# A change to a kernel

A Trainium2 kernel in raw Bass. Each change is traced through the code before it is run; then its result is given, and at the end why.

## The inputs

From the reference program:

~~~python
D_MODEL = 1024
BATCH = 1
SEQ = 256
DEPTH = 2
N_BRANCH = 4
HEAD_DIM = 64
BRANCH_WIDTH = D_MODEL // N_BRANCH
N_HEADS = BRANCH_WIDTH // HEAD_DIM
NORM_EPS = 1e-6
RW_DECAY_LORA = 64
RW_AAA_LORA = 64
RW_GATE_LORA = 128
RW_DECAY_SCALE = 0.606531
RW_LN_EPS = 64e-5
SB_BLOCK = 128
RET_CHUNK = 128
RET_GN_EPS = 1e-5
ROPE_BASE = 10000.0
CONV_WIDTH = 31
CONV_LN_EPS = 1e-5
D_FF = 2816
N_EXPERTS = 8
TOP_K = 2
D_FF_EXPERT = 1408
MOE_BLOCK = 256
RW_IN = 3 * BRANCH_WIDTH + RW_DECAY_LORA + RW_AAA_LORA + RW_GATE_LORA
SB_IN = 3 * BRANCH_WIDTH
RET_IN = 4 * BRANCH_WIDTH
CONV_IN = 2 * BRANCH_WIDTH
N_IN = RW_IN + SB_IN + RET_IN + CONV_IN
MIX_SPLITS = [RW_IN, RW_IN + SB_IN, RW_IN + SB_IN + RET_IN]
RW_SPLITS = [BRANCH_WIDTH, 2 * BRANCH_WIDTH, 3 * BRANCH_WIDTH,
             3 * BRANCH_WIDTH + RW_DECAY_LORA, 3 * BRANCH_WIDTH + RW_DECAY_LORA + RW_AAA_LORA]
RMS_EPS = 1e-6
ROPE_THETA = 500000.0
SSD_HEAD_DIM = 64
SSD_D_INNER = D_MODEL
SSD_GROUPS = 4
def setup_inputs(seed=0):
    out = dict(first_inputs(seed))
    for name, value in second_inputs(seed + 1).items():
        if name != "x":
            out[name + "_2"] = value
    return out
def setup_inputs(seed=0):
    import zlib
    import numpy as np
    out = dict(_drawn_inputs(seed))
    spreads = {}
    factors = {'rw_k_k': 3.319,
     'rw_ln_b': 8.0,
     'sb_q_norm': 2.706,
     'conv_b': 6.321,
     'conv_ln_b': 8.0,
     'even_conv_b_2': 6.727,
     'even_q_norm_2': 8.0,
     'even_k_norm_2': 8.0,
     'odd_norm_w_2': 6.285,
     'odd_q_norm_2': 8.0,
     'odd_k_norm_2': 8.0}
    for name, (base, spread) in spreads.items():
        noise = np.random.default_rng([zlib.crc32(name.encode()), seed]).standard_normal(out[name].shape)
        drawn = base * np.exp(spread * noise) if base else spread * noise
        out[name] = jnp.asarray(drawn.astype(out[name].dtype))
    for name, factor in factors.items():
        out[name] = (out[name] * factor).astype(out[name].dtype)
    return out
~~~

## The kernel

This version passes the check below. Parts that the changes do not touch are left out, as marked.

~~~python
import concourse.bass as bass
from concourse import mybir
from contextlib import ExitStack
from collections import namedtuple
import numpy as np
F = mybir.dt.float32
U32 = mybir.dt.uint32
I32 = mybir.dt.int32
R = mybir.dt.float32r
ALU = mybir.AluOpType
ACT = mybir.ActivationFunctionType
AX = mybir.AxisListType
T = 256
# ... lines 14 to 53 left out
    for key, half, width in (("pr", 32, 64), ("pp", 8, 16)):
# ... lines 55 to 70 left out
    put("cp", np.tile(c, (2, 1)))
    put("sp", np.tile(s, (2, 1)))
    put("cpe", np.tile(c[:, PLACE], (2, 1)))
    put("spe", np.tile(s[:, PLACE], (2, 1)))
# ... lines 75 to 127 left out
MUL, ADD, SUB, MAX, MIN = ALU.mult, ALU.add, ALU.subtract, ALU.max, ALU.min
# ... lines 129 to 143 left out
SETS = (2, 2, 2, 1, 1, 1, 1, 1)
GROUPS = ((0,), (1,), (2,), (3, 4), (5, 6), (7,))
CHUNKS = ((0, 512), (512, 512), (1024, 384))
HALVES = (slice(0, 64), slice(64, 128))
def loads(w):
# ... lines 149 to 171 left out
    def up(name, w1, w3, j, nt):
        for k, W in ((1, w1), (3, w3)):
            piece(f"{name}.{k}", j, W[:, 256 * j:min(256 * j + 256, 128 * nt)])
# ... lines 175 to 183 left out
    def expert_up(p, ch):
        c0, width = CHUNKS[ch]
# ... lines 186 to 217 left out
    def up(self, engine, *name):
        self.count[engine] += 1
        if name:
            assert name not in self.table, name
            self.table[name] = engine, self.count[engine]
        return self.sems[engine], 1
    def on(self, *name):
        engine, value = ("PE", 1) if self.known is None else self.known[name]
        return self.sems[engine], value
    def now(self, engine):
        return self.sems[engine], self.count[engine]
class Rehearsal:
    def then_inc(self, sem, n):
        return self
    def wait_ge(self, sem, n):
        return self
# ... lines 234 to 237 left out
def build(nc, w, shapes, cst, par, xT, outT):
    ctx = ExitStack()
    with ctx:
# ... lines 241 to 259 left out
        LOADS, li = loads({k: np.broadcast_to(np.float32(0), n) for k, n in shapes.items()})
# ... lines 261 to 264 left out
        warm, first_half, c0_in, par_in, c1_in, c2_in, lora_in, out_done = (
            sem(k) for k in ("warm_zeros", "first_half_landed", "c0_landed", "par_landed", "c1_landed", "c2_landed", "lora_landed", "out_landed"))
        sems = {"PE": sem("tensor_done"), "V": sem("vector_done"), "A": sem("scalar_done"), "G": sem("gpsimd_done")}
        counts = [Counts(sems)]
        def up(engine, *name):
            return counts[0].up(engine, *name)
        def on(*name):
            return counts[0].on(*name)
        def now(engine):
            return counts[0].now(engine)
# ... lines 275 to 291 left out
        def c(k, p=128, p0=0):
            g, o, n = where[k]
            return CT[g][p0:p0 + p, o:o + n]
        def pc(k, j=0, p0=0, p1=128):
            o, n = poff[k]
            return P_[p0:p1, o + j:o + j + 1]
# ... lines 298 to 303 left out
        ident = c("id")
# ... lines 305 to 312 left out
        def mm(e, out, l, r, start):
            return e.matmul(out, l, r, start=start, stop=True, skip_group_check=True)
# ... lines 315 to 323 left out
        def stt(e, out, a, s, b, o0, o1):
            return e.scalar_tensor_tensor(out=out, in0=a, scalar=s, in1=b, op0=o0, op1=o1)
        def ts(e, out, a, s1, s2, o0, o1=None):
            return e.tensor_scalar(out, a, s1, None, o0) if o1 is None else e.tensor_scalar(out, a, s1, s2, o0, o1)
        def tanh2(e, out, x, bias=0.0):
            return e.activation(out, x, ACT.Tanh, bias=bias, scale=0.5)
        def copy(e, out, x, scale=1.0):
            return e.activation(out, x, ACT.Copy, scale=scale)
        def exp(e, out, x, **k):
            return e.activation(out, x, ACT.Exp, **k)
        def root(e, x, y, a):
            ts(e, y.bitcast(I32), x.bitcast(I32), -0.5, 1595932665.0, MUL, ADD).then_inc(*up("V"))
# ... lines 336 to 338 left out
            e.tensor_tensor(a, a, x, MUL).then_inc(*up("V"))
# ... lines 340 to 344 left out
            e.tensor_tensor(a, a, x, MUL).then_inc(*up("V"))
# ... lines 346 to 349 left out
        def sums(e, cols_, tiles):
# ... lines 351 to 354 left out
        def spread(e, b, rs, js):
            for q, j in enumerate(js):
                for i in range(2):
                    for h in range(2):
                        last = mm(e, b[64 * h:64 * h + 64, T * q + 128 * i:T * q + 128 * i + 128],
                                  rs[:, i, j, h:h + 1].broadcast_to([128, 64]), ident, True)
# ... lines 361 to 384 left out
                round_part(e, i, q)
        def round_part(e, i, q):
            z, to = in_halves(i, q, (parts_of(i)[0], raw_of(i)))
            copy(e, to[0], to[1]).then_inc(*up("A", z % "hi", i))
        def pool_free(e):
            if now("G")[1]:
# ... lines 391 to 397 stand in the diff
            for q in range(2 if i in HALVED else 1):
                rest_part(e, i, q, engine)
        def rest_part(e, i, q, engine):
            hi, lo = parts_of(i)
            z, (l_, r_, h_) = in_halves(i, q, (lo, raw_of(i), hi))
            e.wait_ge(*on(z % "hi", i))
# ... lines 404 to 409 left out
        def rests(e, i):
            for j in range(0 if i == 0 else i + AHEAD, min(i + AHEAD + 1, len(LOADS))):
                if j not in pool_pieces and j not in late_pieces:
                    rest_piece(e, j, "V")
# ... lines 414 to 443 left out
            e.tensor_tensor(SQ[:, 0:2, :], SQ[:, 0:2, :], SQ[:, 2 * j:2 * j + 2, :], ADD).then_inc(*up("V", "joined", n, j))
# ... lines 445 to 461 left out
        def norm_pe(e, n):
# ... lines 463 to 466 left out
            last.then_inc(*up("PE", "norm wide", n))
        def begin_pe(e, n, pieces, between=None):
# ... lines 469 to 490 left out
        def gain_act(e, n, j):
# ... lines 492 to 495 left out
            for k in (2 * j, 2 * j + 1):
                copy(e, H[0][:, k, :], X[:, k, :], scale=pc(NORM_KEY[n], k)).then_inc(*(up("A", "gained hi", n, j) if k % 2 else up("A")))
        def gain_dve(e, n, j):
            e.wait_ge(*on("gained hi", n, j))
            for k in (2 * j, 2 * j + 1):
                stt(e, H[1][:, k, :], X[:, k, :], pc(NORM_KEY[n], k), H[0][:, k, :].bitcast(F), MUL, SUB).then_inc(
                    *(up("V", "gained lo", n, j) if k % 2 else up("V")))
        def wide_act(e, n):
            e.wait_ge(*on("norm wide", n))
            copy(e, WIDE, NORM_BANK[n][:, 0:T]).then_inc(*up("A", "wide", n))
        def widened(e, n, i, out, b):
            e.wait_ge(*on("used", i))
            e.wait_ge(*on("wide", n))
            return e.tensor_tensor(out, two(b), WIDE.unsqueeze(1).broadcast_to([128, 2, T]), MUL)
        def norm_factor(e, n):
            x, r, a = (z[:, 0:2] for z in rt2)
            e.wait_ge(*on("squares", n, 3))
            ts(e, x, NORM_BANK[n][:, 0:129:128], 1.0 / DM, EPS, MUL, ADD).then_inc(*up("V"))
            e.wait_ge(*now("V"))
            root(e, x, r, a).then_inc(*up("V", "norm root", n))
        def norm_dve(e, n, tmp):
            e.wait_ge(*on("wide", n))
            for j in range(8):
                stt(e, tmp[:, j, :], X[:, j, :], pc(NORM_KEY[n], j), WIDE, MUL, MUL).then_inc(*up("V", "normed", n, j))
# ... lines 520 to 522 left out
        def norm_rest(e, n, tmp, k):
            e.wait_ge(*on("H hi", n, k))
            e.tensor_tensor(H[1][:, k:k + 2, :], tmp[:, k:k + 2, :], H[0][:, k:k + 2, :].bitcast(F), SUB).then_inc(*up("V", "H lo", n, k))
# ... lines 526 to 541 left out
        ar = Arena(0)
# ... lines 543 to 545 left out
        own = ar.at
# ... lines 547 to 594 left out
        def bulk_pe(e, l):
            def one(name, j, u):
# ... lines 597 to 601 left out
                column_tile(e, p, bank_of(u), H, 1).then_inc(*up("PE", "used", p))
# ... lines 603 to 718 left out
                e.tensor_tensor(BP[i][1], BV[i], BP[i][0].bitcast(F), SUB).then_inc(*up("V", "branch lo", l, i))
# ... lines 720 to 749 left out
                e.tensor_tensor(Mo, Mo, v, ADD).then_inc(*up("V", "merged", l, n))
# ... lines 751 to 788 left out
        def stick_dve(e, l):
# ... lines 790 to 806 left out
            for h in range(4):
                u, w_ = s_u[h % 2], s_w[h % 2]
# ... lines 809 to 820 left out
        def stick_act(e, l):
# ... lines 822 to 826 left out
            for h in range(4):
                u, w_ = s_u[h % 2], s_w[h % 2]
# ... lines 829 to 906 left out
            e.tensor_tensor(d, y, y, MUL).then_inc(*up("V", "heads squares", *key))
# ... lines 908 to 915 left out
            e.tensor_tensor(y, y, two(b), MUL).then_inc(*up("V"))
# ... lines 917 to 924 left out
            e.tensor_tensor(c_up[:, :, 30:286], acc, d, MUL).then_inc(*up("V"))
# ... lines 926 to 930 left out
                    e.wait_ge(sems["V"], now("V")[1] - 1)
# ... lines 932 to 938 left out
            e.tensor_tensor(d, acc, acc, MUL).then_inc(*up("V", "conv squares", l))
# ... lines 940 to 947 left out
            e.tensor_tensor(acc, acc, b[:, 0:T].unsqueeze(1).broadcast_to([128, 2, T]), MUL).then_inc(*up("V"))
# ... lines 949 to 964 left out
                e.tensor_tensor(s_, r_tm, r_t2, ADD).then_inc(*up("V", "rotated", l, i))
# ... lines 966 to 972 left out
                e.tensor_tensor(u[:, 0:256], b2[:, 0:256], dk, MUL).then_inc(*up("V"))
                e.tensor_tensor(u[:, 256:384], b2[:, 256:384], dk[:, 0:128], MUL).then_inc(*up("V", "ret masked", l, h))
# ... lines 975 to 1189 left out
            e.tensor_tensor(rd[:, 6:8, :], pz[:, 6:8, 0:T], pz[:, 6:8, 1:T + 1], SUB).then_inc(*up("V"))
# ... lines 1191 to 1196 left out
            e.tensor_tensor(rd[:, 0:6, :], pz[:, 0:6, 0:T], pz[:, 0:6, 1:T + 1], SUB).then_inc(*up("V"))
# ... lines 1198 to 1216 left out
            e.tensor_tensor(rtmp, kk, kk, MUL).then_inc(*up("V", "kk squares", l))
            e.wait_ge(*on("Pi", l))
            e.tensor_tensor(cum, cum, sig, SUB).then_inc(*up("V", "decay before", l))
# ... lines 1220 to 1229 left out
            e.tensor_tensor(k, k, rtmp, MUL).then_inc(*up("V"))
# ... lines 1231 to 1233 left out
            e.tensor_tensor(kk, kk, two(b6), MUL).then_inc(*up("V"))
            e.wait_ge(*now("V"))
            e.tensor_tensor(be, kk, aa, MUL).then_inc(*up("V"))
            e.wait_ge(*now("V"))
            e.tensor_tensor(be, be, Pi, MUL).then_inc(*up("V", "beta", l))
            e.tensor_tensor(ka, k, Pi, MUL).then_inc(*up("V", "kappa", l))
# ... lines 1240 to 1244 left out
                e.tensor_tensor(AR[:, i, :, 0, :], ch(kk)[:, i], ch(Pm)[:, i], MUL).then_inc(*up("V"))
                e.tensor_tensor(AR[:, i, :, 1, :], ch(r)[:, i], ch(Pp)[:, i], MUL).then_inc(*up("V", "AR", l, i))
            yield
            e.wait_ge(*on("bonus sums", l))
            e.tensor_tensor(bon, two(b7), v, MUL).then_inc(*up("V", "bon", l))
# ... lines 1250 to 1262 left out
                    e.tensor_copy(Ym8[HALVES[q]], eye).then_inc(*up("V"))
                    e.tensor_copy(Xm[HALVES[q]], eye).then_inc(*(up("V", "eye", l) if q else up("V")))
# ... lines 1265 to 1271 left out
                    e.tensor_tensor(Am, m3(Gm)[:, :, 0:64], msk, MUL).then_inc(*up("V", "level mask", l, lv + 1))
                e.wait_ge(*on("X product", l, lv))
                e.tensor_tensor(Xm, Xm, eight(bx), SUB).then_inc(*up("V"))
                e.wait_ge(*on("Y product", l, lv))
                e.tensor_tensor(Ym8, Ym8, eight(by), SUB).then_inc(*up("V", "Y", l, lv))
# ... lines 1277 to 1283 left out
                    e.tensor_tensor(W, W, b6[hs, 0:256], SUB).then_inc(*up("V", "W", l, q))
# ... lines 1285 to 1290 left out
                        e.tensor_tensor(St, St, ps, ADD).then_inc(*up("V"))
# ... lines 1292 to 1302 left out
            e.tensor_tensor(cum, cum, bon, ADD).then_inc(*up("V"))
            e.wait_ge(*now("V"))
            e.tensor_tensor(cum, cum, gg, MUL).then_inc(*up("V", "branch", l, 0))
# ... lines 1306 to 1315 left out
            e.tensor_tensor(Am, m3(Gm)[:, :, 0:64], msk, MUL).then_inc(*up("G", "level mask", l, 0))
# ... lines 1317 to 1486 left out
        def down_pe(e, name, part, j, nt, first, banks=B[4:8]):
# ... lines 1488 to 1551 left out
            e.tensor_tensor(hid[1][:, 2 * j:2 * j + m, :], v, hid[0][:, 2 * j:2 * j + m, :].bitcast(F), SUB).then_inc(*up("V", "hid lo", name, j))
        def add_X(e, n, j, value, ready):
            e.wait_ge(*ready)
            e.tensor_tensor(X[:, 2 * j:2 * j + 2, :], X[:, 2 * j:2 * j + 2, :], value, ADD).then_inc(*up("V", "added", n, j))
# ... lines 1556 to 1613 left out
        GROUP_OF = {p: g for g, ps in enumerate(GROUPS) for p in ps}
# ... lines 1615 to 1690 left out
            e.tensor_copy(m_lg, B[5][:, 0:16].rearrange("p (i e) -> p i e", i=2)).then_inc(*up("V"))
# ... lines 1692 to 1698 left out
            e.tensor_copy(m_fx, m_idx).then_inc(*up("V"))
# ... lines 1700 to 1704 left out
            e.tensor_tensor(m_sel, m_s1, m_s2, ADD).then_inc(*up("V", "selected"))
            norm_factor(e, 3)
            e.tensor_tensor(m_gs[:, :, 0:1], m_mx[:, :, 1:2], m_mx[:, :, 0:1], SUB).then_inc(*up("V"))
            e.wait_ge(*now("V"))
            e.tensor_tensor(m_gs[:, :, 0:1], m_gs[:, :, 0:1], rt2[1][:, 0:2].unsqueeze(2), MUL).then_inc(*up("V", "logit gap"))
# ... lines 1710 to 1712 left out
            e.tensor_tensor(m_v, B[5][:, 16:32].rearrange("p (i e) -> p i e", i=2), m_sel, MUL).then_inc(*up("V"))
# ... lines 1714 to 1718 left out
            e.tensor_reduce(m_q, m_which, AX.X, ADD).then_inc(*up("V"))
# ... lines 1720 to 1725 left out
            e.tensor_reduce(m_who, m_ids, AX.X, ADD).then_inc(*up("V"))
            e.wait_ge(*now("V"))
            e.tensor_copy(m_int, m_who).then_inc(*up("V", "experts known"))
            by_turn(e, m_v, m_vp)
        def by_turn(e, src, dst):
            wide = m_which.unsqueeze(1).broadcast_to([128, 2, 8, 8])
            e.tensor_tensor(m_prod, src.unsqueeze(2).broadcast_to([128, 2, 8, 8]), wide, MUL).then_inc(*up("V"))
            e.wait_ge(*now("V"))
            e.tensor_reduce(dst, m_prod, AX.X, ADD).then_inc(*up("V"))
# ... lines 1735 to 1741 left out
            e.tensor_tensor(m_gs[:, :, 2:3], m_gs[:, :, 0:1], m_gs[:, :, 1:2], MUL).then_inc(*up("V"))
# ... lines 1743 to 1750 left out
        def places_dve(e, g):
# ... lines 1752 to 1755 left out
            for blk in range(2):
                for n, p in enumerate(GROUPS[g]):
                    w_ = 128 * SETS[p]
# ... lines 1759 to 1820 left out
        def turn_hidden_dve(e, p, ch, s, b):
            m = CHUNKS[ch][1] // 128
            e.wait_ge(*on("hid hi", p, ch, s))
            if (p, s) in PACKED:
                part = m_hid[s][0][:, 4 * ch:4 * ch + m, :]
# ... lines 1826 to 1843 left out
        def expert_up_pe(e, p, ch, k, h):
            i = li["xu", (p, ch, k, h)]
            wv, width, g = wts(i), CHUNKS[ch][1], GROUP_OF[p]
# ... lines 1847 to 1916 left out
        def moe_act(e):
# ... lines 1918 to 1929 left out
            for p in range(9):
                jobs = turn_jobs(p)
                for i in range(18):
                    piece = turn_piece(p, i)
                    if piece is not None:
# ... lines 1935 to 1939 left out
                        if piece[0] == "xu":
                            _, ch, k, h = piece[1]
                            for s in range(SETS[p] if h else 0):
                                t, width = unit[p, ch, s], CHUNKS[ch][1]
# ... lines 1944 to 1959 left out
                        else:
                            n, half, j = piece[1]
                            for s in range(SETS[n] if j == 2 else 0):
                                e.wait_ge(*on(*down_done(n, half, s)))
                                copy(e, m_y[s][0][:, 512 * half:512 * half + 512], down_bank(n, half, s)[:, :]).then_inc(
# ... lines 1965 to 1978 left out
        def packed_dve(e, p, ch, k, s):
            t, width = unit[p, ch, s], CHUNKS[ch][1]
            v = m_vb[t % 2][0:64, 0:width]
            if k == 1:
                e.wait_ge(*on("gate low", t))
                e.tensor_tensor(gate_sum[:, 0:width], B[t % 2][0:64, 0:width], gate_low[:, 0:width], ADD).then_inc(*up("V", "gate sum", t))
                e.wait_ge(*on("half tanh", t))
                e.wait_ge(*on("gate sum", t))
                stt(e, v, v, 1.0, gate_sum[:, 0:width], ADD, MUL).then_inc(*up("V", "gate out", t))
                return
            e.wait_ge(*on("up low", t))
            e.tensor_tensor(up_sum[:, 0:width], B[2 + t % 2][0:64, 0:width], up_low[:, 0:width], ADD).then_inc(*up("V"))
            e.wait_ge(*now("V"))
            e.wait_ge(*on("gate out", t))
            if ch == 0:
                e.wait_ge(*on("PT", p, s))
            stt(e, v, v, m_gh[0:64, 2 * p + s:2 * p + s + 1], up_sum[:, 0:width], MUL, MUL).then_inc(*up("V", "hidden", t))
        def moe_dve(e):
# ... lines 1997 to 2009 left out
            for p in range(9):
# ... lines 2011 to 2013 left out
                for i in range(18):
                    piece = turn_piece(p, i)
                    if piece is not None:
                        if (p, i) != (8, 9):
                            rests(e, li[piece])
                        if piece[0] == "xu":
                            _, ch, k, h = piece[1]
                            for s in range(SETS[p] if h else 0):
                                t, width = unit[p, ch, s], CHUNKS[ch][1]
# ... lines 2023 to 2026 left out
                                if k == 1:
                                    e.wait_ge(*on("half tanh", t))
                                    stt(e, v, v, 1.0, B[t % 2][:, 0:width], ADD, MUL).then_inc(*up("V", "gate out", t))
                                else:
                                    e.wait_ge(*on(*up_done(p, ch, 3, s)))
                                    e.wait_ge(*on("gate out", t))
                                    if ch == 0:
                                        e.wait_ge(*on("PT", p, s))
                                    stt(e, v, v, m_gh[:, 2 * p + s:2 * p + s + 1], B[2 + t % 2][:, 0:width], MUL, MUL).then_inc(*up("V", "hidden", t))
# ... lines 2036 to 2053 left out
        def moe_pool(e):
            for p in range(8):
                for half in range(2):
                    rest_piece(e, li["xd", (p, half, 2)], "G")
        def qk_evac(e, i, u, b, raw, sq, f0, placed):
            rounds(e, i)
            e.wait_ge(*on("used", i))
            for q in range(2):
                dst, src = raw[:, f0 + q, :], two(b)[:, q, :]
                if placed:
                    dst, src = dst.rearrange("p (a m) -> p m a", a=4), src.rearrange("p (m a) -> p m a", a=4)
                copy(e, dst, src).then_inc(*(up("A", "raw", i) if q else up("A")))
            if u >= 2:
                e.wait_ge(*on("head sums", i - 2))
            e.wait_ge(*on("raw", i))
            e.activation(sq[u % 2], raw[:, f0:f0 + 2, :], ACT.Square).then_inc(*up("A", "out", i))
        def qk_sums(e, i, n, f0, sq):
# ... lines 2071 to 2074 left out
            last.then_inc(*up("PE", "head sums", i))
        def qk_factors(e, i, n, name):
            r, x, a = (z[:, 0:4 * n] for z in (rt_[1], rt_[0], rt_[2]))
            e.wait_ge(*on("head sums", i))
            ts(e, x, B[7][:, 0:4 * n], 1.0 / 64, EPS, MUL, ADD).then_inc(*up("V"))
# ... lines 2080 to 2083 left out
            ts(e, rv_[:, :, 0:n // 2, :], rv_[:, :, 0:n // 2, :], -0.125, None, MUL).then_inc(*up("V", "factors", name))
        def turn_pe(e, name, tiles, banks2, tmps, n):
            r = factor_view(rt_, n)
            e.wait_ge(*on("factors", name))
            for s in range(len(tiles) + 1):
                if s:
                    e.wait_ge(*on("unturned", name, s - 1))
                if s < len(tiles) and tiles[s][2]:
# ... lines 2092 to 2137 stand in the diff
                    case = cases[t]
                    for a in case.after:
                        e.wait_ge(*on(*a))
                    if t >= 3:
                        e.wait_ge(*on("attended", name, t - 3))
                    if t >= 2:
                        e.wait_ge(*on("weights by key", name, t - 2, 1))
                    for at, n, qs, keys, _, _ in case.parts:
                        for hh in range(2):
                            last = mm(e, case.banks[hh][:, at:at + n], qs(hh), keys(hh), True)
                    last.then_inc(*up("PE", "scores", name, t))
# ... lines 2149 to 2158 stand in the diff
                    if name == "eo" and t == 2:
                        for z_ in v_in:
                            e.wait_ge(z_, 16 * 8 * 3)
                    if name == "oo" and t == 2:
# ... lines 2163 to 2168 stand in the diff
                    last.then_inc(*up("PE", "values", name, t - 2))
                yield
        def attend_dve(e, name, cases, z):
            for t in range(len(cases) + 2):
                if t < len(cases):
                    case, m = cases[t], z.m[t % 2]
                    e.wait_ge(*on("scores", name, t))
                    for hh in range(2):
                        v = z.v[t % 2][hh]
                        if t >= 2:
                            e.wait_ge(*on("weights turned", name, t - 2, hh))
                        for at, n, _, _, f_, mask in case.parts:
                            stt(e, v[:, at:at + n], case.banks[hh][:, at:at + n], f_(hh), mask, MUL, ADD).then_inc(*up("V"))
                        e.wait_ge(*now("V"))
                        for k, (at, n) in enumerate(case.sums):
                            last = e.tensor_reduce(m[:, 0, hh, k:k + 1], v[:, at:at + n], AX.X, MIN)
# ... lines 2185 to 2196 stand in the diff
                if t < len(cases):
                    m = z.m[t % 2]
                    for hh in range(2):
                        e.wait_ge(*on("weights", name, t, hh))
                        e.reciprocal(m[:, 2, hh, :], m[:, 1, hh, :]).then_inc(*up("V", "one over sum", name, t, hh))
                    yield
        def last_rest(e, name, cases):
            attend_rest(e, name, cases[-1])
            yield
        def attend_rest(e, name, case):
            j, hi, (whole, lo) = case.part
            e.wait_ge(*on("hid hi", name, j))
            e.tensor_tensor(lo, whole, hi.bitcast(F), SUB).then_inc(*up("V", "hid lo", name, j))
        def attend_act(e, name, cases, z):
            for t in range(len(cases) + 2):
                if t < len(cases):
                    case, m = cases[t], z.m[t % 2]
                    for hh in range(2):
                        v = z.v[t % 2][hh]
                        e.wait_ge(*on("top", name, t, hh))
                        for k, (at, n) in enumerate(case.sums):
                            last = exp(e, v[:, at:at + n], v[:, at:at + n], scale=-1.0, bias=m[:, 0, hh, k:k + 1], accum_out=m[:, 1, hh, k:k + 1])
                            last.then_inc(*(up("A", "weights", name, t, hh) if k == len(case.sums) - 1 else up("A")))
                if 1 <= t <= len(cases):
                    n = 128 * len(cases[t - 1].blocks)
                    if t >= 3:
                        e.wait_ge(*on("values", name, t - 3))
                    for hh in range(2):
                        e.wait_ge(*on("weights turned", name, t - 1, hh))
# ... lines 2226 to 2238 stand in the diff
                    copy(e, hi, whole).then_inc(*up("A", "hid hi", name, j))
                yield
        def out_pe(e, name, part, nt, banks):
            for j in range(nt // 2):
                down_pe(e, name, part, j, nt, j == 0, banks)
                yield
# ... lines 2245 to 2260 left out
        xd, cbm = ea(2, 1024), ea(384)
        e_u = [ea(384) for _ in range(2)]
# ... lines 2263 to 2265 left out
        e_tmps = [tuple(ea(T) for _ in range(3)) for _ in range(2)]
# ... lines 2267 to 2271 left out
        e_pad = [pa(2, T + 3) for _ in range(2)]
# ... lines 2273 to 2279 left out
        e_tiles = []
        for hp in range(4):
            e_tiles += [(4 * g + hp, "eqn", False) for g in range(3)] + [(12 + 4 * g + hp, "ekn", True) for g in range(3)]
        e_tmps = [e_tmps[s % 2] for s in range(len(e_tiles))]
# ... lines 2284 to 2286 left out
        def even_case(hp, i):
            own = slice(128 * i, 128 * i + 128)
            def part(g, at, n, ks, mask):
# ... lines 2290 to 2309 left out
        def y_act(e):
            for j in range(4):
                if j == 0:
                    e.wait_ge(*on("turned", "even", 23))
                    e.wait_ge(*on("y normed", 7))
                copy(e, y_hi[:, 2 * j:2 * j + 2, :], xbc[:, 2 * j:2 * j + 2, :]).then_inc(*up("A", "hid hi", "eo", j))
# ... lines 2316 to 2351 left out
        def dil_act(e):
            for u, (name, j) in enumerate(DIL):
                p, b = li[name, j], dil_bank(u)
                if name == "ev":
# ... lines 2356 to 2360 left out
                    copy(e, e_vn[j % 2][:, u % 2, :], b[:, 0:256]).then_inc(*up("A", "out", p, u % 2))
# ... lines 2362 to 2502 left out
        def ssd_dve(e):
# ... lines 2504 to 2549 left out
            for f in range(8):
                g = f // 2
                stt(e, y[:, f, :], y[:, f, :], pc("esn", f), B[1 + g // 2][:, T * (g % 2):T * (g % 2) + T], MUL, MUL).then_inc(*up("V", "y normed", f))
# ... lines 2553 to 2555 left out
        def even_out_pe(e):
            e.wait_ge(*on("attended", "eo", 5))
# ... lines 2558 to 2573 left out
        def even_act(e):
# ... lines 2575 to 2579 left out
            for u in range(14):
                if u < 13:
# ... lines 2582 to 2586 left out
                    if name == "exbc":
                        e.wait_ge(*on("tap pads"))
                        if j >= 2:
                            e.wait_ge(*on("tap sum", j - 2))
                            e.wait_ge(*on("xbc", j - 2))
                        else:
                            e.wait_ge(*on("tap weights"))
                        if j < 3:
                            e.wait_ge(*on("widened", p))
                        else:
                            copy(e, e_pad[j % 2][:, :, 3:T + 3], two(B[u % 8])).then_inc(*up("A"))
# ... lines 2598 to 2602 left out
                    elif name == "edt":
                        copy(e, dtT, B[u % 8][0:16, 0:T]).then_inc(*up("A", "out", p))
# ... lines 2605 to 2610 left out
                if 1 <= u <= 8:
                    j = u - 1
                    e.wait_ge(*on("tap sum", j))
# ... lines 2614 to 2616 left out
        def even_dve(e):
# ... lines 2618 to 2625 left out
            ts(e, cw, pcs("ecw").rearrange("p (a b) -> p a b", a=16), 0.5, None, MUL).then_inc(*up("V"))
            ts(e, cbi, pcs("ecb"), 0.5, None, MUL).then_inc(*up("V", "tap weights"))
# ... lines 2628 to 2631 left out
            for u in range(13):
# ... lines 2633 to 2638 left out
                if name == "exbc":
# ... lines 2640 to 2642 left out
                    for t in range(3):
                        if t:
                            e.wait_ge(*now("V"))
                        for i in range(2):
                            f, acc = 2 * j + i, e_acc[j % 2][:, i, :]
                            last = stt(e, acc, e_pad[j % 2][:, i, t:t + T], cw[:, f, t:t + 1], acc, MUL, ADD)
                            last.then_inc(*(up("V", "tap sum", j) if (t, i) == (2, 1) else up("V")))
                    if j == 0:
                        e.wait_ge(*on("tap sum", 0))
# ... lines 2652 to 2654 left out
                else:
                    e.wait_ge(*on("silu", p))
                    stt(e, zs[:, 2 * j:2 * j + 2, :], e_gt, 1.0, two(B[u % 8]), ADD, MUL).then_inc(*up("V", "out", p))
                    if j == 0:
                        ts(e, dtT, dtT, pc("edt", 0, 0, 16), None, ADD).then_inc(*up("V", "dt biased"))
                    if j == 2:
                        step_sizes_dve(e)
            e.wait_ge(c2_in, 16)
            e.tensor_copy(one_hot, ident[0:16, 0:16]).then_inc(*up("V"))
# ... lines 2664 to 2667 left out
            walk(EVEN, reciprocals=True, bulk=dil_dve(e), D=ssd_dve(e), Q=turn_dve(e, "even", e_tiles, (B[3], B[7]), e_tmps, e_raw),
# ... lines 2669 to 2675 left out
            join_squares(e, 5, 1)
            gain_dve(e, 5, 3)
            join_squares(e, 5, 2)
        def even_pool(e):
            e.wait_ge(*on(*x_done(4, 3)))
            for z in e_pad:
# ... lines 2682 to 2689 stand in the diff
        o_sq = [o_oT[:, 0:2, :], o_oT[:, 2:4, :]]
        o_tmps = [tuple(oa(T) for _ in range(3)) for _ in range(2)]
        o_z = attend_buffers(oa, 384, 2)
        o_gt = oa(2, T)
        o_oThi = oa(8, T, dt=R)
        o_n = o_g
        o_rs = factor_view(rt_, 16)
        o_tiles = []
        for hp in range(8):
            o_tiles += [(hp, "oqn", False), (8 + hp, "okn", True)]
        o_tmps = [o_tmps[s % 2] for s in range(len(o_tiles))]
        def odd_case(hp):
            ca = c("ca")
            def part(i, at, mask):
                return (at, 128 * i + 128, lambda hh: o_raw[HALVES[hh], hp, 128 * i:128 * i + 128],
                        lambda hh: o_raw[HALVES[hh], 8 + hp, 0:128 * i + 128], lambda hh: o_rs[:, i, hp, hh:hh + 1], mask)
# ... lines 2706 to 2708 left out
            after = [("turned", "odd", 2 * hp + 1)]
            if hp == 2:
                after.append(("out", li["ov", 3], 0))
            return Case(after, ((B[0], B[2], B[4])[hp % 3], (B[1], B[3])[hp % 2]),
                        [part(0, 0, ca[:, 128:256]), part(1, 128, ca)], [(0, 128), (128, 256)], [0, 1, 1],
# ... lines 2714 to 2717 left out
        ODDP = [("oqk", j) for j in range(8)] + [("ov", j) for j in range(4) for _ in range(2)] + [("og", j) for j in range(4)]
        ODD = "." * 10 + ".QQ.Q.QQ.AR.QQ.AR...." + "AQRQ." * 5 + "AR." + "AOALOOO"
        assert ODD.count(".") == 26
        def odd_bank(u):
            return B[5] if ODDP[u][0] == "og" else B[6] if u == 2 else B[1] if u == 3 else B[4 + u % 2]
# ... lines 2723 to 2749 left out
        def oddp_act(e):
            for u, (name, j) in enumerate(ODDP[3:], 3):
                p, b = li[name, j], odd_bank(u)
                if name == "ov":
# ... lines 2754 to 2756 left out
                    copy(e, o_v[:, u % 2, 256 * j:256 * j + 256], b[:, 0:256]).then_inc(*up("A", "out", p, u % 2))
# ... lines 2758 to 2783 left out
        def odd_out_pe(e):
            e.wait_ge(*on("attended", "oo", 5))
            for j in (2, 3):
                e.wait_ge(*on("out", li["og", j]))
            yield from out_pe(e, "oo", odd_part, 8, B[4:8])
        def odd_pe(e):
            begin_pe(e, 5, [(li["oqk", 0], B[4]), (li["oqk", 1], B[5]), (li["oqk", 2], B[6])])
            walk(ODD, bulk=oddp_pe(e), Q=turn_pe(e, "odd", o_tiles, (B[6], B[7]), o_tmps, 16),
                 A=attend_pe(e, "oo", o_cases, o_z), O=odd_out_pe(e))
        def odd_act(e):
# ... lines 2794 to 2799 left out
            for j in range(3):
                e.wait_ge(*on("raw", li["oqk", j]))
                if j == 2:
                    e.wait_ge(*on("head sums", li["oqk", 0]))
                e.activation(o_sq[j % 2], o_raw[:, 2 * j:2 * j + 2, :], ACT.Square).then_inc(*up("A", "out", li["oqk", j]))
            walk(ODD, reciprocals=True, bulk=oddp_act(e), A=attend_act(e, "oo", o_cases, o_z), O=out_act(e, "oo", 8))
        def odd_dve(e):
            norm_factor(e, 5)
            rests(e, li["oqk", 0])
            rests(e, li["oqk", 1])
            norm_dve(e, 5, o_n)
            rests(e, li["oqk", 2])
            for j in range(3):
                widened(e, 5, li["oqk", j], o_raw[:, 2 * j:2 * j + 2, :], B[4 + j]).then_inc(*up("V", "raw", li["oqk", j]))
            walk(ODD, reciprocals=True, bulk=oddp_dve(e), Q=turn_dve(e, "odd", o_tiles, (B[6], B[7]), o_tmps, o_raw),
# ... lines 2815 to 2824 stand in the diff
            mix_pe(e, 1)
            moe_pe(e)
            even_pe(e)
            odd_pe(e)
        def vector_program(e):
            mix_dve(e, 0)
# ... lines 2831 to 2838 left out
            mix_act(e, 1)
            moe_act(e)
            even_act(e)
            odd_act(e)
        def gpsimd_program(e):
            mix_pool(e, 0)
# ... lines 2845 to 2851 stand in the diff
            e.wait_ge(*on("out", li["ev", j], 1))
            for a in range(4):
                for h in range(2):
                    p0 = 64 * (a % 2) + 32 * h
                    e.dma_start(e_v[p0:p0 + 32, a // 2, 256 * j:256 * j + 256], e_vn[j % 2][a:128:4, h, :]).then_inc(v_in[j % 2], 16)
        def sync_program(e):
# ... lines 2858 to 2863 left out
            for i, piece in enumerate(LOADS):
                if i == 0:
                    continue
                if piece.turn is not None and piece.turn not in who:
                    e.wait_ge(*on("experts known"))
                    who[piece.turn] = e.value_load(m_int[0:1, piece.turn:piece.turn + 1], min_val=0, max_val=7)
# ... lines 2870 to 2884 left out
                raw = raw_of(i)
# ... lines 2886 to 2889 left out
                e.dma_start(raw, src[:, 0:piece.kt * piece.n]).then_inc(landed[i % RAW], 16)
# ... lines 2891 to 2922 left out
~~~

## The check

Each version is built for the chip and then run in the instruction-level simulator with its race detector on. The run must end, and the outputs must be finite and agree with the reference within bounds. A version can fail by a data race, a semaphore race, a deadlock, NaN or inf, wrong values, a read of memory that it has not written, or a refusal by the build. The simulator fills memory that was never written with NaN and refuses most reads of bytes that still belong to an earlier tile.

## Change 1, to the kernel above

~~~diff
--- before.py
+++ after.py
@@ -391,7 +391,7 @@
                 e.wait_ge(*now("G"))
         odd_late = [li["og", 2], li["og", 3]] + [li["oo.2", j] for j in range(4)]
         even_late = [li["eg", 0], li["eg", 1]] + [li["eo.2", j] for j in range(6)]
-        pool_pieces = {li["xd", (p, half, 2)] for p in range(8) for half in range(2)} | set([] + odd_late)
+        pool_pieces = {li["xd", (p, half, 2)] for p in range(8) for half in range(2)}
         def rest_piece(e, i, engine):
             if engine == "G":
                 pool_free(e)
@@ -2092,46 +2092,36 @@
                     spread(e, banks2[0], r, [tiles[s][0]]).then_inc(*up("PE", "key factors", name, s))
                 if s:
                     if s >= 2:
-                        e.wait_ge(*on("sin part", name, s - 2))
+                        e.wait_ge(*on("turned", name, s - 2))
                     mm(e, banks2[1][:, 0:T], c("pp"), tmps[s - 1][2], True).then_inc(*up("PE", "turn", name, s - 1))
                 yield
         def turn_dve(e, name, tiles, banks2, tmps, raw):
+            cos, sin = {"even": (c("cpe"), c("spe")), "odd": (c("cp"), c("sp"))}[name]
             for s in range(len(tiles) + 1):
                 if s < len(tiles):
                     j, key, is_k = tiles[s]
-                    un = tmps[s][2]
+                    own, un, across = tmps[s]
                     if s >= 2:
-                        e.wait_ge(*on("turn", name, s - 2))
-                        e.wait_ge(*on("cos part", name, s - 2))
+                        e.wait_ge(*on("turned", name, s - 2))
                     if is_k:
                         e.wait_ge(*on("key factors", name, s))
-                        stt(e, un, raw[:, j, :], pc(key), banks2[0][:, 0:T], MUL, MUL).then_inc(*up("V", "unturned", name, s))
+                        stt(e, un, raw[:, j, :], pc(key), banks2[0][:, 0:T], MUL, MUL).then_inc(*up("V"))
+                        e.wait_ge(*now("V"))
+                        e.tensor_tensor(across, un, sin, MUL).then_inc(*up("V", "unturned", name, s))
+                        e.tensor_tensor(own, un, cos, MUL).then_inc(*up("V", "own part", name, s))
                     else:
-                        ts(e, un, raw[:, j, :], pc(key), None, MUL).then_inc(*up("V", "unturned", name, s))
+                        stt(e, across, raw[:, j, :], pc(key), sin, MUL, MUL).then_inc(*up("V", "unturned", name, s))
+                        stt(e, own, raw[:, j, :], pc(key), cos, MUL, MUL).then_inc(*up("V", "own part", name, s))
                 if s:
-                    tmp, tm2, un = tmps[s - 1]
                     e.wait_ge(*on("turn", name, s - 1))
-                    e.tensor_tensor(tm2, banks2[1][:, 0:T], c({"even": "spe", "odd": "sp"}[name]), MUL).then_inc(*up("V", "sin part", name, s - 1))
-                    e.wait_ge(*on("cos part", name, s - 1))
-                    e.wait_ge(*now("V"))
-                    e.tensor_tensor(raw[:, tiles[s - 1][0], :], tmp, tm2, ADD).then_inc(*up("V", "turned", name, s - 1))
-                yield
-        def turn_pool(e, name, tiles, tmps, pieces={}):
-            for s in range(len(tiles) + 1):
-                if s:
-                    tmp, tm2, un = tmps[s - 1]
-                    if s >= 3:
-                        e.wait_ge(*on("turned", name, s - 3))
-                    e.wait_ge(*on("unturned", name, s - 1))
-                    pool_free(e)
-                    e.tensor_tensor(tmp, un, c({"even": "cpe", "odd": "cp"}[name]), MUL).then_inc(*up("G", "cos part", name, s - 1))
-                if s in pieces:
-                    rest_piece(e, pieces[s], "G")
+                    e.wait_ge(*on("own part", name, s - 1))
+                    e.tensor_tensor(raw[:, tiles[s - 1][0], :], banks2[1][:, 0:T], tmps[s - 1][0], ADD).then_inc(*up("V", "turned", name, s - 1))
+                yield
         Case = namedtuple("Case", "after banks parts sums blocks vals out gate part")
-        Buffers = namedtuple("Buffers", "v t d m")
+        Buffers = namedtuple("Buffers", "v t m")
         def attend_buffers(ar, n, groups):
             return Buffers([[ar(n) for _ in range(2)] for _ in range(2)], [[ar(n) for _ in range(2)] for _ in range(2)],
-                           [[[ar(128) for _ in range(groups)] for _ in range(2)] for _ in range(2)], [ar(3, 2, groups) for _ in range(2)])
+                           [ar(3, 2, groups) for _ in range(2)])
         def attend_pe(e, name, cases, z):
             for t in range(len(cases) + 2):
                 if t < len(cases):
@@ -2149,10 +2139,9 @@
                 if 1 <= t <= len(cases):
                     case = cases[t - 1]
                     for hh in range(2):
-                        e.wait_ge(*on("diagonal", name, t - 1, hh))
-                        for j, k in enumerate(case.blocks):
-                            last = mm(e, case.banks[hh][:, 128 * j:128 * j + 128], z.v[(t - 1) % 2][hh][:, 128 * j:128 * j + 128],
-                                      z.d[(t - 1) % 2][hh][k], True)
+                        e.wait_ge(*on("weights", name, t - 1, hh))
+                        for j in range(len(case.blocks)):
+                            last = e.transpose(case.banks[hh][:, 128 * j:128 * j + 128], z.v[(t - 1) % 2][hh][:, 128 * j:128 * j + 128], ident)
                         last.then_inc(*up("PE", "weights turned", name, t - 1, hh))
                 if t >= 2:
                     case = cases[t - 2]
@@ -2163,6 +2152,12 @@
                         e.wait_ge(*on("out", li["ov", 3], 1))
                     for hh in range(2):
                         e.wait_ge(*on("weights by key", name, t - 2, hh))
+                        e.wait_ge(*on("one over sum", name, t - 2, hh))
+                    for k in range(len(case.sums)):
+                        for hh in range(2):
+                            last = mm(e, case.banks[0][HALVES[hh], 256 + 128 * k:384 + 128 * k],
+                                      z.m[t % 2][:, 2, hh, k:k + 1].broadcast_to([128, 64]), ident, True)
+                    last.then_inc(*up("PE", "sums wide", name, t - 2))
                     for n, (val, at, w_, to) in enumerate(case.vals):
                         for hh in range(2):
                             last = mm(e, case.banks[0][HALVES[hh], to:to + w_], val(hh), z.t[t % 2][hh][:, at:at + w_], n == 0)
@@ -2185,12 +2180,16 @@
                             last.then_inc(*(up("V", "top", name, t, hh) if k == len(case.sums) - 1 else up("V")))
                 if t >= 2:
                     case = cases[t - 2]
-                    o = case.banks[0][:, 0:max(to + w_ for _, _, w_, to in case.vals)]
+                    width = 128 * len(case.sums)
+                    o, over = case.banks[0][:, 0:width], case.banks[0][:, 256:256 + width]
+                    if case.gate.shape != o.shape:
+                        o, over = (z_.rearrange("p (a m) -> p a m", a=2) for z_ in (o, over))
+                    e.wait_ge(*on("out", li["og", (t - 2) // 2] if name == "oo" else li["eg", (t - 2) // 4]))
+                    e.wait_ge(*on("sums wide", name, t - 2))
+                    stt(e, case.gate, over, 0.5, case.gate, MUL, MUL).then_inc(*up("V"))
                     e.wait_ge(*on("values", name, t - 2))
-                    if case.gate.shape != o.shape:
-                        o = o.rearrange("p (a m) -> p a m", a=2)
-                    e.wait_ge(*on("out", li["og", (t - 2) // 2] if name == "oo" else li["eg", (t - 2) // 4]))
-                    stt(e, case.out, o, 0.5, case.gate, MUL, MUL).then_inc(*up("V", "attended", name, t - 2))
+                    e.wait_ge(*now("V"))
+                    e.tensor_tensor(case.out, o, case.gate, MUL).then_inc(*up("V", "attended", name, t - 2))
                 if t >= 3 and cases[t - 3].part is not None:
                     attend_rest(e, name, cases[t - 3])
                 yield
@@ -2226,13 +2225,6 @@
                         copy(e, z.t[(t - 1) % 2][hh][:, 0:n], cases[t - 1].banks[hh][:, 0:n]).then_inc(*up("A", "weights by key", name, t - 1, hh))
                 if t < len(cases):
                     yield
-                    for hh in range(2):
-                        e.wait_ge(*on("one over sum", name, t, hh))
-                        if t >= 2:
-                            e.wait_ge(*on("weights turned", name, t - 2, hh))
-                        for k in range(len(cases[t].sums)):
-                            last = copy(e, z.d[t % 2][hh][k], ident, scale=z.m[t % 2][:, 2, hh, k:k + 1])
-                            last.then_inc(*(up("A", "diagonal", name, t, hh) if k == len(cases[t].sums) - 1 else up("A")))
                 if t >= 2 and cases[t - 2].part is not None:
                     j, hi, (whole, _) = cases[t - 2].part
                     e.wait_ge(*on("attended", name, t - 2))
@@ -2682,8 +2674,6 @@
                 pool_free(e)
                 last = e.memset(z[:, :, 0:3], 0.0)
                 last.then_inc(*(up("G", "tap pads") if z is e_pad[1] else up("G")))
-            e.wait_ge(c2_in, 16)
-            turn_pool(e, "even", e_tiles, e_tmps)
         oa = Arena(0)
         o_raw = oa(16, T)
         o_v, o_g, (o_oT, o_oTlo) = oa(2, 1024), oa(8, T), in_place(oa, 8, T)
@@ -2815,10 +2805,6 @@
                  A=attend_dve(e, "oo", o_cases, o_z), L=last_rest(e, "oo", o_cases), O=out_dve(e, "oo", 8))
             for j in range(4):
                 add_X(e, 6, j, two(B[4 + j]), filled("oo", j))
-        def odd_pool(e):
-            turn_pool(e, "odd", o_tiles, o_tmps, {9: odd_late[0], 11: odd_late[1], 15: odd_late[2]})
-            for p in odd_late[3:]:
-                rest_piece(e, p, "G")
         def tensor_program(e):
             mix_pe(e, 0)
             ffn_pe(e)
@@ -2845,7 +2831,6 @@
             mix_pool(e, 1)
             moe_pool(e)
             even_pool(e)
-            odd_pool(e)
         def x_quarter(j):
             return xT[:, 2 * j:2 * j + 2, :]
         def place_values(e, j):
~~~

### Trace

1. The hunks, in order.
- `pool_pieces`: drops `odd_late`, the six pieces og 2, og 3 and oo.2 0 to 3.
- `turn_pe`: the wait for bank `banks2[1]` becomes "turned" s-2 instead of "sin part" s-2.
- `turn_dve`: the sin product moves ahead of the `pp` matmul, and the cos product moves onto VectorE. `tmps[s]` is unpacked as `own, un, across`. `turn_pool` is removed.
- `Buffers`: field `d` is removed.
- `attend_pe`: the weights are turned with `e.transpose` after "weights". New matmuls spread 1/sum into `case.banks[0][:, 256 + 128k : 384 + 128k]` and raise "sums wide".
- `attend_dve`: `case.gate` is scaled in place by `over`, then multiplied with `o`.
- `attend_act`: the "diagonal" copies are removed.
- `even_pool` loses its `c2_in` wait and `turn_pool`; `odd_pool` and its call are removed.

2. The six pieces. Does anyone still write their low halves? `rests` calls `rest_piece(e, j, "V")` when `j not in pool_pieces and j not in late_pieces`, so VectorE takes them unless they are in `late_pieces`. The definition of `late_pieces` and the body of `oddp_dve` are left out. `moe_pool` still covers the "xd" pieces, which remain in the set.

3. Rotation arithmetic. `tmps[s-1][2]` is now `across`, so the sum is P(un·sin) + un·cos, where it was (P un)·sin + un·cos. The two agree if `sin` has the same value on both rows of a pair and P carries the sign. If the table carried the sign, the result would flip. The lines that build `pp`, `s` and `c` are left out.

4. Rotation ordering. There are two sets, `tmps[s % 2]`.
- Trip s=0: VectorE writes `across` and `own` of set 0. TensorE at s=1 waits for "unturned" 0, which sits on the `across` write.
- Trip s=2 rewrites set 0 after `e.wait_ge(*on("turned", name, 0))`. That add came after "turn" 0 (TensorE's read of `across`) and itself read `own`. On a key tile the reads of `un` complete by that tile's "own part", which its add waits for.
- `banks2[1]` is read only by the add. The matmul for tile s-1 waits for "turned" s-2, the previous add.
- `banks2[0]`: `spread` at s follows "unturned" s-1, a later VectorE count than the `stt` that read the previous key factors.
- Last trip, s=16 for odd: only the add of tile 15 runs, after "turn" 15.
- Cycle test: "turned" s-2 is raised in VectorE trip s-1, which needs "turn" s-2 from TensorE trip s-1, already issued. No cycle forms.
- The removed block took the waits `c2_in`, "turned" s-3, "unturned" and `pool_free`. VectorE has `e.wait_ge(c2_in, 16)` before its EVEN walk, and ODD follows that walk. `cpe` and `spe` are therefore covered.
- The add has a single PSUM input, which is legal.

5. Transposes.
- They overwrite `case.banks[hh]`, which VectorE read for the scores of t-1. "weights" t-1 follows "top" t-1, which follows `e.wait_ge(*now("V"))` after those reads.
- `z.v` is rewritten at t+1 only after "weights turned" t-1.
- The operands are the same float32 `v` and `ident` that ScalarE and `spread` use. The Trainium skill, "PSUM — Partial Sum Buffer", states that a transpose writes the input dtype uncast, so a 4-byte output matches the bank.
- The scale 1/sum is now per query column. For odd, k=0 covers queries 0 to 127 and k=1 covers 128 to 255, width 256, columns 256 to 512, which fit one bank of 512.

6. `z.m` slot reuse. At trip t TensorE reads `z.m[t % 2][:, 2]` for case t-2. VectorE's reciprocal for case t writes the same bytes later in its trip t. Before that, VectorE executes `e.wait_ge(*on("sums wide", name, t - 2))`, and that closes the write-after-read. The read itself follows "one over sum" t-2. That signal comes from the tail of VectorE trip t-2, which needs only "weights" t-2, so no cycle arises.

7. Is `case.banks[0]` free when the sums are written? Columns 256 to 384 held turned weights of case t-2. ScalarE's read of them ends at "weights by key" t-2, which is waited for just above the new matmuls. The bank is reused three cases later, after "attended" t-3, which follows both VectorE reads. The sums matmuls use start=True and come before the values group, whose n=0 matmul starts afresh. That clears bits only, so the sums stay as data.

8. Does VectorE read the bank while TensorE is still writing it? The TensorE lines for odd, t=2, case 0, bank B[0]:
- four `mm` into `B[0][HALVES[hh], 256:384]` and `[384:512]`, the last with `.then_inc(*up("PE", "sums wide", name, 0))`;
- at once, with no wait between, `mm(e, case.banks[0][HALVES[hh], to:to + w_], ...)` for each of `case.vals`, ending in "values" 0.

The VectorE lines for t=2:
- `e.wait_ge(*on("out", li["og", 0]))` and `e.wait_ge(*on("sums wide", name, 0))`;
- `stt(e, case.gate, over, 0.5, case.gate, MUL, MUL)`, which reads `B[0][:, 256:512]` on all 128 partitions;
- only afterwards `e.wait_ge(*on("values", name, 0))`.

The earlier VectorE waits in that trip are "scores" 2 and "weights turned" 0. Both are raised before the values matmuls in TensorE's program. The values matmuls wait for nothing that this `stt` raises. So a VectorE read of columns 256 to 512 and TensorE writes to columns 0 to 256 of B[0] are unordered. The writes cover partitions 0 to 63 and 64 to 127, so all four quadrants are shared.

The Trainium skill, "PSUM — Partial Sum Buffer", states that a TensorE write and a VectorE read on one bank × quadrant collide even at disjoint columns, and that guards go by bank, not by address. The old code read the bank only after "values".

The same pair recurs at t=5 (case 3, B[0]) and at t=9 (case 7, B[2]). In the even block, which runs first, it appears at t=2 on that case's `banks[0]`. For "eo" the wait "out" eg 0 comes from the projection. Nothing printed places it after "values" 0. No wait in any trip orders the pair.

9. The rest of `attend_dve`. `e.wait_ge(*now("V"))` orders the gate write before the final product. Each instruction has one PSUM input. `o` has width 128·len(sums); the even `vals` lines that would confirm the width are left out. Removing `d` shrinks what `attend_buffers` takes and moves `m` and the buffers allocated after it to lower columns.

10. Weighing. Steps 4 to 7 close on printed waits. Steps 2 and 3 rest on unseen lines and give no printed fault; a sign error there would show only in the final comparison. Step 8 is an unordered TensorE write and VectorE read of one PSUM bank, missing on every schedule and met at the first attention output of the even block. The forecast is a data race reported as a PSUM bank conflict between the `stt` on `over` and the values matmuls.

Verdict before the run: it fails with a data race (chance of passing: 22 in 100).

### Result

The version failed with a data race.

~~~text
PsumBankConflict: PSUM bank conflict (core 0): DVE READ(b0) and the earlier PE WRITE(b0) both use PSUM bank 0, partitions 0-31, and nothing orders them: the earlier instruction is PE instruction #11015 and engine DVE is only synchronized with PE instructions through #11008.
Prior Instruction I-12313 :  PE Matmult out=[dt.float32@b0_set:[[512, 64], [1, 128]]] in=[dt.float32@s_arena_set+4480:[[24072, 128], [1, 128]], dt.float32@s_arena_set+17345:[[24072, 128], [1, 64]]] start_tensor_calc=False stop_tensor_calc=True tile_size=(128, 64) tile_position=(0, 0) 
Current Instruction I-17326 : DVE TensorScalarPtr wait:S[tensor_done]>=745 out=[dt.float32@s_arena_set+19393:[[24072, 128], [1, 2], [4, 64]]] in=[dt.float32@b0_set+256:[[512, 128], [1, 128]], 0.5, dt.float32@s_arena_set+19393:[[24072, 128], [1, 2], [4, 64]]] op0=AluOpType.mult reverse0=False op1=AluOpType.mult reverse1=False apply_transpose=False is_tensor_scalar_addr=False is_scalar_tensor_tensor=True is_tensor_tensor_scan=False negate_second_output=False  update:S[vector_done]++1
~~~

## Trying a fix

Step 8 found this fault. PE #11015, into `b0` partitions 0-31 and columns from 0, is a values matmul; the DVE read at `b0`+256 is the `stt` on `over`, synchronized only through #11008. It must wait for "values", which also follows the sums.

~~~diff
--- before.py
+++ after.py
@@ -2186,7 +2186,6 @@
                         o, over = (z_.rearrange("p (a m) -> p a m", a=2) for z_ in (o, over))
                     e.wait_ge(*on("out", li["og", (t - 2) // 2] if name == "oo" else li["eg", (t - 2) // 4]))
-                    e.wait_ge(*on("sums wide", name, t - 2))
+                    e.wait_ge(*on("values", name, t - 2))
                     stt(e, case.gate, over, 0.5, case.gate, MUL, MUL).then_inc(*up("V"))
-                    e.wait_ge(*on("values", name, t - 2))
                     e.wait_ge(*now("V"))
                     e.tensor_tensor(case.out, o, case.gate, MUL).then_inc(*up("V", "attended", name, t - 2))
~~~

The "values" count comes after every sums and values matmul of the case, so both VectorE reads find the bank quiet; the slot of `z.m` is still guarded before its reciprocal. VectorE already waited for "values" in this trip before raising anything else, so no deadlock is added. No count changes. The remaining risk lies in what the first fault hid: the sign of the sine table, the six pieces given back to VectorE, and left-out case widths. Chance of passing: 80 in 100.

The patched version passed the check.

The run confirms that waiting for "values" clears the conflict and that no hidden fault followed; the patched version was not run on a chip. The patch cures the fault. It gives up the overlap of the gate scaling with the values matmuls, and "sums wide" is left without a waiter. In the forecast, "before raising anything else" is false: in the failing version "top" and the count of the `stt` on `over` came before the "values" wait. No deadlock is added all the same, because the values matmuls wait for nothing that this `stt` raises.

## Why change 1 failed

The deciding rule comes from the Trainium skill, "PSUM — Partial Sum Buffer": two engines on one bank × quadrant at the same time collide even at disjoint columns. On a chip this raises `PSUM_COLLISION` and readers mostly get wrong data, so the harm is real (not run).

Before the change, `e.wait_ge(*on("values", name, t - 2))` stood ahead of the only read of the bank in the output step of `attend_dve`.

The trace in hindsight. Step 8 decided it: it named the engines, the bank and the missing wait, and placed the first case in the even block.

Steps 2, 3 and 9 rested on left-out lines: `late_pieces` and `oddp_dve`, the `pp` and sin tables, the even `vals`. The patched version only moves one wait and drops another, so its pass in the simulator bears out all three: the six pieces get their low halves, the sign of the rotation holds, and the width of `o` is right. Step 7 has the bank reused three cases later; the printed lines show that for the odd block alone, since the banks of the even cases are left out. The message gives bank 0 for the even case but does not name the trip, so t=2 is likely rather than shown. In the patched version the `z.m` reuse of step 6 is closed by "values" t-2.

To carry over. When a change adds an earlier signal so that VectorE or ScalarE can read part of a PSUM bank, check whether later matmuls write the same bank and quadrant, even at other columns. Where they do, either the read must wait for the last of them, or they must wait for the read.
